# A change to a kernel

A Trainium2 kernel in raw Bass. Each change is traced through the code before it is run; then its result is given, and at the end why.

## The inputs

From the reference program:

~~~python
D_MODEL = 1024
BATCH = 1
SEQ = 128
DEPTH = 2
DEC_BATCH = 1
DEC_SEQ = 256
PAST_LEN = 128
GRID_W = 64
POS_BASE = 10000.0
N_MIXERS = 2
N_LAYERS_A = (DEPTH + 1) // 2
N_LAYERS_B = DEPTH // 2
N_DIR = 2
CHUNK = 64
HA = 8
DKA = 128
DVA = 128
CONV_K = 3
HB = 8
DKB = 128
DVB = 128
N_EXPERTS = 16
N_GROUPS = 4
EXP_PER_GROUP = N_EXPERTS // N_GROUPS
TOP_K = 2
D_FF = 512
EPS = 1e-6
PA = 2 * HA * DKA + 2 * HA * DVA + 2 * N_DIR * HA
CONV_CH = 2 * HA * DKA + HA * DVA
PB = 2 * HB * DKB + 2 * HB * DVB + 2 * N_DIR * HB
kernel_name = "bidir_gdn_mlstm_prefix_diffusion_step"
~~~

The reference program's inputs, by name, type and shape:

~~~text
x_prompt: float32 [1, 128, 1024]
x_sample: float32 [1, 256, 1024]
state_gdn_S: float32 [1, 1, 2, 8, 128, 128]
state_mlstm_C: float32 [1, 1, 2, 8, 128, 128]
state_mlstm_n: float32 [1, 1, 2, 8, 128]
state_mlstm_m: float32 [1, 1, 2, 8]
c: float32 [1, 1024]
c_ctx: float32 [1024]
ada_w: float32 [2, 1024, 6144]
ada_b: float32 [2, 6144]
norm1_g: float32 [2, 1024]
norm2_g: float32 [2, 1024]
gdn_w_in: float32 [1, 1024, 4128]
gdn_conv_w: float32 [1, 3, 3072]
gdn_a_log: float32 [1, 2, 8]
gdn_dt_bias: float32 [1, 2, 8]
gdn_norm_g: float32 [1, 128]
gdn_w_out: float32 [1, 1024, 1024]
mlstm_w_in: float32 [1, 1024, 4128]
mlstm_gate_b: float32 [1, 2, 2, 8]
mlstm_norm_g: float32 [1, 128]
mlstm_w_out: float32 [1, 1024, 1024]
router_w: float32 [1024, 16]
router_bias: float32 [16]
exp_w_gate: float32 [2, 16, 1024, 512]
exp_w_up: float32 [2, 16, 1024, 512]
exp_w_down: float32 [2, 16, 512, 1024]
final_norm_g: float32 [1024]
~~~

## The kernel

This version passes the check below. Parts that the changes do not touch are left out, as marked.

~~~python
from contextlib import ExitStack
import concourse.bass as bass
import numpy as np
from concourse import mybir
F32 = mybir.dt.float32
I32 = mybir.dt.int32
U32 = mybir.dt.uint32
ALU = mybir.AluOpType
ACT = mybir.ActivationFunctionType
AX_X = mybir.AxisListType.X
P = 128
D = 1024
KD = D // P
T_PROMPT = 128
T_SAMPLE = 256
T = T_PROMPT + T_SAMPLE
NT = T // P
DEPTH = 2
H = 8
N_DIR = 2
# ... lines 21 to 27 left out
FF = 512
# ... lines 29 to 32 left out
LEVELS = 6
SLOT = 4096
ADA_BLOCKS = DEPTH * 6 * D // 512
# ... lines 36 to 39 left out
C_ID = 0
# ... lines 41 to 57 left out
    same = (j // CHUNK) == (i // CHUNK)
    for d in range(N_DIR):
        before = (j <= i) if d == 0 else (j >= i)
        c[:, C_INCL + d * P:C_INCL + (d + 1) * P] = same & before
        for lev in range(LEVELS):
# ... lines 63 to 92 left out
    def __init__(self, eng, sem, base=0, turn=None, per=0):
        self.eng, self.sem, self.base, self.turn, self.per, self.n = eng, sem, base, turn, per, 0
# ... lines 95 to 100 left out
def wait_turn(eng, sem, value, held, held_value):
    if not isinstance(value, int):
        value = eng.snap(eng.to_reg(value))
    eng.wait_ge(held, held_value)
    eng.wait_ge(sem, value)
def program(nc, a):
    with ExitStack() as ctx:
        def sb(name, shape, dt=F32):
            return ctx.enter_context(nc.sbuf_tensor(name, shape, dt))
        def sem(name):
            return ctx.enter_context(nc.semaphore(name))
        def dram(name, shape, dt=F32):
            return nc.dram_tensor(name, shape, dt, kind="Internal").ap()
        bank = ctx.enter_context(nc.psum_tensor("bank", [P, 8, 512], F32))
        slot = sb("slot", [P, 6, SLOT])
        const = sb("const", [P, C_ALL])
        xT = sb("xT", [P, KD, T])
        hnT = sb("hnT", [P, KD, T])
        yT = sb("yT", [P, KD, T])
        mod = sb("mod", [P, DEPTH, 6, KD, 2])
        gain = sb("gain", [P, 2 * DEPTH, KD, 2])
        norm_g = sb("norm_g", [P, 2 * DEPTH + 1, KD])
# ... lines 123 to 128 stand in the diff
        router = sb("router", [P, KD, E])
        router_b = sb("router_b", [P, E])
# ... lines 131 to 137 stand in the diff
            lo = at[0]
            at[0] += n
            assert at[0] <= SCR, at[0]
            return scr[:, lo:lo + n]
        def units(x):
# ... lines 143 to 148 stand in the diff
        gate_z = take(T)
        square = take(2 * T).rearrange("p (s t) -> p s t", s=2)
# ... lines 151 to 160 left out
        Dm = slot[:, 5, 0:NU * P]
        DT = slot[:, 5, NU * P:2 * NU * P]
        X = slot[:, 5, 2 * NU * P:3 * NU * P]
        nwT = slot[:, 5, 3 * NU * P:4 * NU * P]
        kbT = slot[:, 5, 4 * NU * P:5 * NU * P]
        LT = slot[:, 1, 0:NU * P]
        qnT = slot[:, 1, NU * P:NU * P + T]
# ... lines 168 to 174 stand in the diff
        hn_d = [dram(f"hn_d{i}", [T, D]) for i in range(DEPTH)]
        list_d = [dram(f"list_d{i}", [N_PASSES * P, 2]) for i in range(DEPTH)]
        out_d = [dram(f"out_d{i}", [2 * T, D]) for i in range(DEPTH)]
        ident = const[:, C_ID:C_ID + P]
        ones = const[:, C_ONES:C_ONES + P]
        eps_col = const[:, C_EPS:C_EPS + 1]
        incl = const[:, C_INCL:C_INCL + N_DIR * P].rearrange("p (d i) -> p d i", d=N_DIR)
        def level_mask(lev):
# ... lines 183 to 196 stand in the diff
        hn_scaled = sem("hn_scaled")
        hn_ready = sem("hn_ready")
# ... lines 199 to 201 left out
        rows_out = sem("rows_out")
        cols_mm = sem("cols_mm")
        cols_ready = sem("cols_ready")
        wout_in = sem("wout_in")
        delta_mm = sem("delta_mm")
# ... lines 207 to 212 stand in the diff
                nc.scalar.activation(yT[:, k, :], xT[:, k, :], ACT.Square).then_inc(sq_ready, 1)
            act.wait_ge(ss_ready, n + 1)
# ... lines 215 to 218 left out
            if n < 2 * DEPTH:
                layer, sub = n // 2, n % 2
                for k in range(KD):
                    act.wait_ge(hn_scaled, 2 * (n * KD + k + 1))
                    for g, lo, hi in SPANS:
                        nc.scalar.activation(hnT[:, k, lo:hi], hnT[:, k, lo:hi], ACT.Identity,
                                             bias=mod[:, layer, 3 * sub, k, g:g + 1]).then_inc(hn_ready, 1)
# ... lines 226 to 238 left out
        def residual_dve(dve, n):
            layer, sub = n // 2, n % 2
            for c in range(KD):
                dve.wait_ge(delta_mm, n * KD + c + 1)
                for g, lo, hi in SPANS:
                    nc.vector.scalar_tensor_tensor(
                        out=xT[:, c, lo:hi], in0=bank[:, c, lo:hi], scalar=mod[:, layer, 3 * sub + 2, c, g:g + 1],
                        in1=xT[:, c, lo:hi], op0=ALU.mult, op1=ALU.add).then_inc(moved, 1)
# ... lines 247 to 278 left out
        def gdn_gates_act(act):
# ... lines 280 to 284 left out
            nc.scalar.activation(W[2], W[1], ACT.Ln, bias=ones[0:R, 0:1]).then_inc(gate_act, 1)
            nc.scalar.activation(row_bias[:, 4:5], row_bias[:, 0:1], ACT.Exp).then_inc(gate_act, 1)
            nc.scalar.activation(W[3], bank[0:R, 1, 0:T], ACT.Exp, scale=-1.0).then_inc(gate_act, 1)
# ... lines 288 to 291 left out
            nc.scalar.activation(cols.rearrange("p q t r -> p (q t r)")[:, 0:4 * NT * R],
                                 bank[:, 2, 0:4 * NT * R], ACT.Copy).then_inc(cols_ready, 1)
        def gdn_gates_dve(dve, step):
            dve.wait_ge(gate_mm, 1)
            nc.vector.tensor_scalar(W[0], bank[0:R, 0, 0:T], row_bias[:, 1:2], None, ALU.add).then_inc(gate_dve, 1)
# ... lines 297 to 310 left out
        def mlstm_gates_act(act):
# ... lines 312 to 316 left out
            nc.scalar.activation(W[3], W[2], ACT.Ln, bias=ones[0:R, 0:1]).then_inc(gate_act, 1)
# ... lines 318 to 322 left out
            nc.scalar.activation(cols.rearrange("p q t r -> p (q t r)")[:, 0:2 * NT * R],
                                 bank[:, 2, 0:2 * NT * R], ACT.Copy).then_inc(cols_ready, 1)
        A0, G0 = 7, 3
        def mlstm_gates_dve(dve, step):
            dve.wait_ge(gate_mm, 2)
            step(nc.vector.tensor_scalar(W[0], bank[0:R, 0, 0:T], row_bias[:, 2:3], None, ALU.add))
            nc.vector.tensor_scalar(W[1], bank[0:R, 1, 0:T], row_bias[:, 3:4], None, ALU.add).then_inc(gate_dve, 1)
# ... lines 330 to 366 left out
        g_w = sem("g_w")
# ... lines 368 to 397 left out
        g_ssb = sem("g_ssb")
        g_o = sem("g_o")
# ... lines 400 to 405 stand in the diff
            kind, d, _ = CHAINS[ch]
            if kind == "s":
# ... lines 408 to 421 left out
        def gdn_pe(pe):
# ... lines 423 to 428 stand in the diff
                    mm.then_inc(g_proj, 1)
# ... lines 430 to 433 left out
                for t in range(NT):
                    mm = nc.tensor.transpose(bank[:, 4, t * P:(t + 1) * P], qkv[:, 2, t * P:(t + 1) * P], ident)
                mm.then_inc(g_tr, 1)
                pe.wait_ge(g_qk, h * 2 + 2)
# ... lines 438 to 443 stand in the diff
                    mm = nc.tensor.matmul(bank[:, 6 + u // NT, t * P:(t + 1) * P], knT[:, t * P:(t + 1) * P],
                                          kbT[:, u * P:(u + 1) * P], start=True, stop=True)
                mm.then_inc(g_kk, 1)
                for t in range(NT):
# ... lines 448 to 453 stand in the diff
                    for t in range(NT):
                        u = g * NT + t
                        mm = nc.tensor.transpose(bank[:, 4 + g, t * P:(t + 1) * P], DT[:, u * P:(u + 1) * P], ident)
                    mm.then_inc(g_ips, 1)
                for lev in range(1, LEVELS):
                    pe.wait_ge(g_lev, h * 5 + lev)
                    for g in range(N_DIR):
                        pe.wait_ge(g_inv, h * 14 + 2 * lev + g + 1)
# ... lines 462 to 466 left out
                    for g in range(N_DIR):
                        pe.wait_ge(g_x, h * 10 + 2 * (lev - 1) + g + 1)
                        for t in range(NT):
                            us = slice((g * NT + t) * P, (g * NT + t + 1) * P)
                            if lev < LEVELS - 1:
                                nc.tensor.matmul(bank[:, 4 + g, t * P:(t + 1) * P], DT[:, us], X[:, us],
                                                 start=True, stop=True)
# ... lines 474 to 479 stand in the diff
                        us = slice((g * NT + t) * P, (g * NT + t + 1) * P)
# ... lines 481 to 493 left out
                for j in range(4):
                    now = [x for x in STEPS if x[1] == j]
                    for ch, _, v, _ in now:
# ... lines 497 to 500 left out
                        if j > 0:
                            pe.wait_ge(g_ssb, h * 10 + STATE_AT[(ch, j - 1)] + 1)
# ... lines 503 to 518 left out
                    for ch, _, v, s in now:
# ... lines 520 to 525 left out
                        if j % 2 == 1:
# ... lines 527 to 536 stand in the diff
                    act.wait_ge(g_proj, h * 4 + s + 1)
                    nc.scalar.activation(qkv[:, s, :], bank[:, s, 0:T], ACT.Identity,
                                         scale=conv_w[:, bass.ds(h, 1), 1, s]).then_inc(g_mid, 1)
# ... lines 540 to 552 left out
                act.wait_ge(cols_ready, 1)
                nc.scalar.activation(hcol[:, :, :].rearrange("p q (d t) -> p q t d", d=N_DIR),
                                     cols[:, :, :, :].rearrange("p q t (d h) -> p q t d h", h=H)[:, :, :, :, bass.ds(h, 1)]
                                     .rearrange("p q t d h -> p q t (d h)"), ACT.Copy).then_inc(g_col, 1)
# ... lines 557 to 560 left out
                for g in range(N_DIR):
                    act.wait_ge(g_ips, h * 22 + g + 1)
                    nc.scalar.activation(Dm[:, g * T:(g + 1) * T], bank[:, 4 + g, 0:T], ACT.Copy).then_inc(g_inv, 1)
                for lev in range(1, LEVELS):
# ... lines 565 to 570 stand in the diff
                                         scale=-1.0).then_inc(g_w2, 1)
                for ch, j, v, _ in STEPS:
# ... lines 573 to 576 left out
                    nc.scalar.activation(vnew[r:r + CHUNK, u * P:(u + 1) * P], bank[r:r + CHUNK, CHAIN_BANK[ch], 0:P],
                                         ACT.Copy).then_inc(g_vsb, 1)
                act.wait_ge(g_o, h * 2 + 1)
                nc.scalar.activation(square[:, 0, :], bank[:, 2, 0:T], ACT.Square).then_inc(g_ors, 1)
                act.wait_ge(g_o, h * 2 + 2)
                nc.scalar.activation(rs[:, 0, :], bank[:, 3, 0:T], ACT.Ln, bias=eps_col,
                                     scale=1.0 / P).then_inc(g_ors, 1)
                act.wait_ge(g_ors, h * 3 + 2)
                nc.scalar.activation(rs[:, 0, :], rs[:, 0, :], ACT.Exp, scale=-0.5).then_inc(g_ors, 1)
        def gdn_dve(dve):
            with dve.Fori(0, H) as h:
# ... lines 588 to 616 left out
                for g in range(N_DIR):
                    v3 = DT[:, g * T:(g + 1) * T].rearrange("p (t i) -> p t i", t=NT)
                    nc.vector.scalar_tensor_tensor(out=v3, in0=v3, scalar=-1.0,
                                                   in1=ident.unsqueeze(1).to_broadcast([P, NT, P]),
                                                   op0=ALU.mult, op1=ALU.add).then_inc(g_inv, 1)
# ... lines 622 to 633 left out
                nc.vector.tensor_tensor(dirs(AT), bank[:, 2, 0:T].unsqueeze(1).to_broadcast([P, N_DIR, T]), dirs(EM),
                                        ALU.mult).then_inc(g_at, 1)
                for lev in range(1, LEVELS):
                    for g in range(N_DIR):
                        gs = slice(g * T, (g + 1) * T)
                        dve.wait_ge(g_ips, h * 22 + 2 + 4 * (lev - 1) + 2 + g + 1)
                        if lev < LEVELS - 1:
# ... lines 641 to 646 stand in the diff
                    kind, d, cs = CHAINS[ch]
# ... lines 648 to 653 left out
                    if old is None:
                        nc.vector.tensor_copy(new, src).then_inc(g_ssb, 1)
                    else:
                        if j == 0:
                            dve.wait_ge(g_state, h * 16 + 16)
                        else:
                            dve.wait_ge(g_ssb, h * 10 + STATE_AT[(ch, j - 1)] + 1)
                        nc.vector.scalar_tensor_tensor(out=new, in0=old, scalar=decay_b[:, end:end + 1], in1=src,
                                                       op0=ALU.mult, op1=ALU.add).then_inc(g_ssb, 1)
# ... lines 663 to 673 stand in the diff
            with pool.Fori(0, H) as h:
                pool.wait_ge(g_col, h * 2 + 2)
                em4 = EM.rearrange("p (d t i) -> p d t i", d=N_DIR, t=NT)
                nc.gpsimd.tensor_tensor(em4, rows_b[:, 0, :, :].rearrange("p d (t i) -> p d t i", t=NT),
                                        hcol[:, 0, :].rearrange("p (d t o) -> p d t o", d=N_DIR, o=1)
                                        .to_broadcast([P, N_DIR, NT, P]), ALU.subtract).then_inc(g_arg, 1)
# ... lines 680 to 682 left out
                nc.gpsimd.tensor_tensor(em4, em4, incl.rearrange("p d (o i) -> p d o i", o=1)
                                        .to_broadcast([P, N_DIR, NT, P]), ALU.mult).then_inc(g_em, 1)
                pool.wait_ge(g_lt, h + 1)
                for lev in range(1, LEVELS):
                    nc.gpsimd.tensor_tensor(
                        levT[:, lev - 1, :].rearrange("p (d t i) -> p d t i", d=N_DIR, t=NT),
                        LT.rearrange("p (d t i) -> p d t i", d=N_DIR, t=NT),
                        level_mask(lev).to_broadcast([P, N_DIR, NT, P]), ALU.mult).then_inc(g_lev, 1)
                nc.gpsimd.tensor_tensor(dirs(qdT), qnT.unsqueeze(1).to_broadcast([P, N_DIR, T]), dirs(decay_b),
                                        ALU.mult).then_inc(g_qd, 1)
# ... lines 693 to 698 stand in the diff
                    sp.dma_start(rows_b[:, q, :, :], src.to_broadcast([P, N_DIR, T])).then_inc(g_rows, 16)
                src = a["gdn_S"].rearrange("(d h) k v -> h k d v", d=N_DIR)[bass.ds(h, 1)]
                sp.dma_start(Ss[:, :, 0, :], src.rearrange("a k d v -> (a k) d v")).then_inc(g_state, 16)
            def store(h):
# ... lines 703 to 719 stand in the diff
        def wout_pe(pe, layer):
            pe.wait_ge(wout_in, 16 * (layer + 1))
            w = slot[:, 2:4, :].rearrange("p s n -> p (s n)").rearrange("p (h n) -> p h n", h=H)
            for c in range(KD):
                for h in range(H):
                    mm = nc.tensor.matmul(bank[:, c, 0:T], w[:, h, c * P:(c + 1) * P], yT[:, h, :],
                                          start=(h == 0), stop=(h == H - 1))
# ... lines 727 to 755 left out
        at[0] = 0
# ... lines 757 to 861 left out
        def mlstm_dve(dve):
            with dve.Fori(0, H) as h:
# ... lines 864 to 875 left out
                for ch, j, s in MCH:
# ... lines 877 to 887 left out
                    else:
                        if j > 0:
                            dve.wait_ge(m_ssb, h * 10 + STATE_AT[(ch, j - 1)] + 1)
                        nc.vector.scalar_tensor_tensor(out=new, in0=old[:, 0:A1], scalar=mrows[:, 1, d, end:end + 1],
                                                       in1=src, op0=ALU.mult, op1=ALU.add).then_inc(m_ssb, 1)
# ... lines 893 to 900 left out
                nc.vector.tensor_tensor(hs, hd[:, 0:T], hd[:, T:2 * T], ALU.add).then_inc(m_h, 1)
# ... lines 902 to 911 left out
        def mlstm_pool(pool):
            with pool.Fori(0, H) as h:
# ... lines 914 to 923 left out
                nc.gpsimd.tensor_tensor(em4, em4, incl.rearrange("p d (o i) -> p d o i", o=1)
                                        .to_broadcast([P, N_DIR, NT, P]), ALU.mult).then_inc(m_em, 1)
# ... lines 926 to 928 left out
        def mlstm_sync(sp):
            def weights(h):
                sp.dma_start(slot[:, 0, :], a["mlstm_w"][bass.ds(h, 1), :, :].rearrange("a p n -> p (a n)")).then_inc(m_w, 16)
            def rows_and_states(h):
                for q in range(3):
                    src = rows_d[1, q].rearrange("(d h) t -> h d t", d=N_DIR)[bass.ds(h, 1), :, :]
                    sp.dma_start(mrows[:, q, :, :], src.to_broadcast([P, N_DIR, T])).then_inc(m_rows, 16)
                src = a["mlstm_C"].rearrange("(d h) k v -> h k d v", d=N_DIR)[bass.ds(h, 1)]
                sp.dma_start(Cs[:, :, 0, 0:A1], src.rearrange("a k d v -> (a k) d v")).then_inc(m_state, 16)
            def store(h):
                wait_turn(sp, m_ssb, h * 10 + 10, rows_out, 80)
# ... lines 940 to 942 left out
            sp.wait_ge(rows_out, 80)
            rows_and_states(0)
            with sp.Fori(0, H - 1) as h:
                wait_turn(sp, m_proj, h * 4 + 4, rows_out, 80)
                weights(h + 1)
                store(h)
                wait_turn(sp, m_h, h + 1, rows_out, 80)
                rows_and_states(h + 1)
            store(H - 1)
        at[0] = 0
        htok = take(2 * D).rearrange("p (s n) -> p s n", s=2)
        XG = take(2 * D).rearrange("p (s n) -> p s n", s=2)
        xgT = take(D)
        sl = take(FF)
        hid = take(FF)
        hidT = take(FF)
        ysb = take(D)
# ... lines 960 to 991 left out
        e_listed = [sem(f"e_listed{i}") for i in range(DEPTH)]
        e_list_in = sem("e_list_in")
        e_lt = sem("e_lt")
        e_expl = sem("e_expl")
# ... lines 996 to 1002 stand in the diff
        w_down = [slot[:, 4, :].rearrange("p (k n) -> p k n", k=KF), slot[:, 3, :].rearrange("p (k n) -> p k n", k=KF)]
# ... lines 1004 to 1039 left out
        def route_act(act, layer):
            for t in range(NT):
# ... lines 1042 to 1044 left out
                for b in range(2):
                    nc.scalar.activation(htok[:, t % 2, b * 512:(b + 1) * 512], bank[:, 2 * (t % 2) + b, :],
                                         ACT.Copy).then_inc(e_tok, 1)
            act.wait_ge(e_shift, layer + 1)
            nc.scalar.activation(rt[0], rt[0], ACT.Exp).then_inc(e_prob, 1)
        def route_dve(dve, layer, step):
# ... lines 1051 to 1098 left out
            TT(rt[6], rt[4], rt[5], ALU.add).then_inc(e_count, 1)
# ... lines 1100 to 1136 left out
            nc.vector.tensor_copy(expl[:, :, 0:N_PASSES], bank[:, 7, 0:2 * N_PASSES].rearrange("p (k n) -> p k n", k=2))\
                .then_inc(e_expl, 1)
# ... lines 1139 to 1145 left out
        def moe_pe(pe, layer, n):
            e = moe[layer]
# ... lines 1148 to 1155 stand in the diff
                        mm = nc.tensor.matmul(bank[:, b, :], xgT[:, k * P:(k + 1) * P], w[:, k, :],
                                              start=(k == 0), stop=(k == KD - 1))
                    mm.then_inc(e["up"], 1)
# ... lines 1159 to 1164 left out
            def down(p, par):
                pe.wait_ge(e["ht"], p + 1)
                pe.wait_ge(e[f"d_in{par}"], loads(p, par, 16))
                for b in range(2):
# ... lines 1169 to 1172 left out
                    mm.then_inc(e["y_ps"], 1)
            def turn_hidden(p):
                pe.wait_ge(e["hid"], p + 1)
                for k in range(KF):
# ... lines 1177 to 1184 stand in the diff
            turn_hidden(0)
            with pe.Fori(1, n - 1, 2) as p:
# ... lines 1187 to 1200 left out
            down(n - 1, 1)
        def moe_act(act, layer, n):
# ... lines 1203 to 1216 stand in the diff
            tokens(0)
            gate(0)
            tokens(1)
            hidden(0)
            with act.Fori(1, n - 1) as p:
# ... lines 1222 to 1228 left out
            out(n - 1)
        def moe_dve(dve, layer, n):
# ... lines 1231 to 1237 stand in the diff
                nc.vector.tensor_tensor(hid, sl, bank[:, 1, :], ALU.mult).then_inc(e["hid"], 1)
# ... lines 1239 to 1245 stand in the diff
            with dve.Fori(1, n - 1) as p:
                product(p)
# ... lines 1248 to 1252 left out
        def moe_start_pool(pool, layer):
            pool.wait_ge(e_place, 2 * layer + 1)
            pool.wait_ge(list_clear, 16 * DEPTH)
# ... lines 1256 to 1262 left out
            pool.wait_ge(e_expl, layer + 1)
            for t in range(NT):
                pool.wait_ge(e_hn_out[t], 16 * (layer + 1))
        def moe_pool(pool, layer, n):
            e = moe[layer]
            def gather(p, par, idx_count):
                nc.gpsimd.tensor_copy(gidx[:, par:par + 1], expl[:, 0, bass.ds(p, 1)]).then_inc(e["idx"], 1)
                wait_turn(pool, e["idx"], idx_count, e_expl, layer + 1)
                nc.gpsimd.indirect_dma_start(XG[:, par, :], None, hn_d[layer],
                                             bass.IndirectOffsetOnAxis(ap=gidx[:, par:par + 1], axis=0),
                                             bounds_check=T - 1, oob_is_err=False).then_inc(e[f"got{par}"], 16)
# ... lines 1274 to 1281 stand in the diff
                pool.sem_inc(e["y_free"], 1)
            pool.sem_inc(e["y_free"], 1)
            gather(0, 0, 1)
            gather(1, 1, 2)
            with pool.Fori(0, n - 2, 2) as p:
                wait_turn(pool, e["xp"], p + 1, e_expl, layer + 1)
                gather(p + 2, 0, p * 2 + 3)
                scatter(p, p * 2 + 4)
                wait_turn(pool, e["xp"], p + 2, e_expl, layer + 1)
# ... lines 1291 to 1294 left out
        def moe_weights(sp, layer):
# ... lines 1296 to 1299 left out
            def gate_up(x, par):
                for dst, name in ((w_gate, "w_g"), (w_up, "w_u")):
                    sp.dma_start(dst[par].rearrange("p k f -> p (k f)"),
                                 a[name][bass.ds(x, 1)].rearrange("a p n -> (a p) n")).then_inc(e[f"gu_in{par}"], 16)
            def down(x, par):
                sp.dma_start(w_down[par].rearrange("p k n -> p (k n)"),
                             a["w_d"][bass.ds(x, 1)].rearrange("a p n -> (a p) n")).then_inc(e[f"d_in{par}"], 16)
# ... lines 1307 to 1312 left out
        def moe_sync(sp, layer, n):
            e, expert, gate_up, down = moe_weights(sp, layer)
            sp.wait_ge(e["up"], 2)
            gate_up(layer * E + 2, 0)
            with sp.Fori(1, n - 3, 2) as p:
                x = [expert(p + i) for i in range(1, 4)]
                wait_turn(sp, e["up"], p * 2 + 2, e_place, 2 * layer + 2)
                gate_up(x[1], 1)
                wait_turn(sp, e["y_ps"], p * 2, e_place, 2 * layer + 2)
                down(x[0], 0)
                wait_turn(sp, e["up"], p * 2 + 4, e_place, 2 * layer + 2)
                gate_up(x[2], 0)
                wait_turn(sp, e["y_ps"], p * 2 + 2, e_place, 2 * layer + 2)
                down(x[1], 1)
            wait_turn(sp, e["up"], n * 2 - 4, e_place, 2 * layer + 2)
            x = [expert(n - 2), expert(n - 1)]
            gate_up(x[1], 1)
            wait_turn(sp, e["y_ps"], n * 2 - 6, e_place, 2 * layer + 2)
            down(x[0], 0)
            wait_turn(sp, e["y_ps"], n * 2 - 4, e_place, 2 * layer + 2)
            down(x[1], 1)
            wait_turn(sp, e["up"], n * 2, e_place, 2 * layer + 2)
            wait_turn(sp, e["y_free"], n + 1, e_place, 2 * layer + 2)
# ... lines 1336 to 1338 left out
        def combine_dve(dve, layer, step):
            dve.wait_ge(e_yk, 32 * (layer + 1))
            for t in range(NT):
                step(nc.vector.tensor_scalar(yk[:, 0, t, :], yk[:, 0, t, :], g_tok_k[0][:, t:t + 1], None, ALU.mult))
                nc.vector.scalar_tensor_tensor(out=yk[:, 0, t, :], in0=yk[:, 1, t, :], scalar=g_tok_k[1][:, t:t + 1],
                                               in1=yk[:, 0, t, :], op0=ALU.mult, op1=ALU.add).then_inc(e_comb, 1)
# ... lines 1345 to 1357 left out
        def _(sp):
            for i in range(6):
                sp.dma_start(slot[:, i, :], a["ada_w"][i]).then_inc(ada_in[i], 16)
                if i == 0:
                    for name, dst in LOADS:
# ... lines 1363 to 1381 stand in the diff
            route_sync(sp, 0)
            lists_sync(sp, 0)
            moe_sync(sp, 0, passes(sp, 0))
            sp.wait_ge(gate_dve, G0 + 2)
            sp.dma_start(rows_d[1, 0], W[11]).then_inc(rows_out, 16)
            sp.wait_ge(gate_act, A0 + 6)
            sp.dma_start(rows_d[1, 1], W[15]).then_inc(rows_out, 16)
            sp.dma_start(rows_d[1, 2], W[16]).then_inc(rows_out, 16)
# ... lines 1390 to 1396 left out
            sp.dma_start(a["o_m"], m_fin[:, 2:3]).then_inc(stored, 16)
            sp.wait_ge(hn_scaled, 2 * KD * (2 * DEPTH + 1))
            sp.dma_start(a["o_y"], hnT[:, :, :]).then_inc(stored, 16)
            sp.wait_ge(stored, 32)
            sp.wait_ge(g_stored, 16 * H)
            sp.wait_ge(m_stored, 16 * H)
# ... lines 1403 to 1427 stand in the diff
                    pe.wait_ge(cols_ready, 2)
                    mlstm_pe(pe)
                wout_pe(pe, layer)
                pe.wait_ge(moved, moved_after(2 * layer + 1))
                block_norm_pe(pe, 2 * layer + 1)
                route_pe(pe, layer)
# ... lines 1434 to 1441 stand in the diff
        @block.scalar
        def _(act):
            act.wait_ge(const_in, 16 * CONST_DMAS)
# ... lines 1445 to 1456 stand in the diff
            moe_act(act, 1, passes(act, 1))
            block_norm_act(act, 4, moved_after(4))
        @block.vector
# ... lines 1460 to 1483 stand in the diff
            route_dve(dve, 0, step)
# ... lines 1485 to 1501 left out
        def _(pool):
            nc.gpsimd.memset(far_f[:, :], float(FAR)).then_inc(far_out, 1)
# ... lines 1504 to 1509 stand in the diff
            moe_pool(pool, 1, passes(pool, 1))
_OUTS = [("o_y", (P, KD, T)), ("o_S", (N_DIR * H, P, P)), ("o_C", (N_DIR * H, P, P + 1)), ("o_m", (N_DIR * H, 1))]
def laid_out(v):
    f = np.ascontiguousarray
    x = np.concatenate([v["x_prompt"][0], v["x_sample"][0]], 0)
    def heads(w):
        w = w[0][:, :4 * D].reshape(KD, P, 4, H, P)
# ... lines 1517 to 1521 left out
    norms = np.stack([v["norm1_g"][0], v["norm2_g"][0], v["norm1_g"][1], v["norm2_g"][1], v["final_norm_g"]])
# ... lines 1523 to 1563 left out
~~~

## The check

Each version is built for the chip and then run in the instruction-level simulator with its race detector on. The run must end, and the outputs must be finite and agree with the reference within bounds. A version can fail by a data race, a semaphore race, a deadlock, NaN or inf, wrong values, a read of memory that it has not written, or a refusal by the build. The simulator fills memory that was never written with NaN and refuses most reads of bytes that still belong to an earlier tile. The race detector takes semaphore waits and drains, with what follows from them, as order. Queue order serves between TensorE's matmuls and transposes, except in the row-tile case below; on another engine it does not order a compute instruction's write after an earlier compute instruction's read, whatever the distance. It also counts as data races, when nothing orders them, two engines on one PSUM bank and 32-partition quadrant, reads included; two matmuls from different row tiles of one tiling mode into one bank and quadrant; and two Pool instructions in which different Q7 cores both read or both write the same 16 partitions, the cores being counted from each operand's start partition. A wait on an engine's compute instruction covers its earlier compute instructions. Most reads of SBUF or PSUM bytes last written under another tensor's name are refused, padding included.

## Change 1, to the kernel above

~~~diff
--- before.py
+++ after.py
@@ -123,6 +123,7 @@
         ada_b = sb("ada_b", [P, DEPTH * 6 * KD])
         cond = sb("cond", [P, KD, 2])
         rs = sb("rs", [P, 2, T])
+        ada_rows = sb("ada_rows", [2, 4, 512])
         head_g = sb("head_g", [P, DEPTH])
         conv_w = sb("conv_w", [P, H, 3, 3])
         w_gates = sb("w_gates", [P, DEPTH, KD, 2 * N_DIR * H])
@@ -131,7 +132,7 @@
         row_bias = sb("row_bias", [N_DIR * H, 5])
         cols = sb("cols", [P, 4, NT, N_DIR * H])
         hcol = sb("hcol", [P, 4, NU])
-        SCR = 13200
+        SCR = 11520
         scr = sb("scr", [P, SCR])
         at = [0]
         def take(n, where=None):
@@ -143,6 +144,7 @@
             return x.rearrange("p (u i) -> p u i", u=NU)
         def dirs(x):
             return x.rearrange("p (d t) -> p d t", d=N_DIR)
+        WORK_AT = 2 * N_DIR * T
         rows_b = take(2 * N_DIR * T).rearrange("p (q d t) -> p q d t", q=2, d=N_DIR)
         decay_b = take(N_DIR * T)
         qkv = take(3 * T).rearrange("p (s t) -> p s t", s=3)
@@ -168,7 +170,7 @@
         knT = slot[:, 1, NU * P + T:NU * P + 2 * T]
         tmpT = slot[:, 1, NU * P + 2 * T:NU * P + 3 * T]
         R = N_DIR * H
-        work = [slot[0:R, 1 + 3 * (i // 10), (i % 10) * T:(i % 10 + 1) * T] for i in range(20)]
+        work = [scr[0:R, WORK_AT + i * T:WORK_AT + (i + 1) * T] for i in range(20)]
         small = sb("small", [R, 8, NC])
         m_fin = sb("m_fin", [R, 3])
         rows_d = dram("rows_d", [DEPTH, 3, R, T])
@@ -183,14 +185,13 @@
             m = const[:, C_LEV + lev * N_DIR * P:C_LEV + (lev + 1) * N_DIR * P]
             return m.rearrange("p (d o i) -> p d o i", d=N_DIR, o=1)
         const_in = sem("const_in")
-        x_in = sem("x_in")
         dve_step = sem("dve_step")
-        act_step = sem("act_step")
         ada_in = [sem(f"ada_in{i}") for i in range(6)]
+        ada_rows_sb = sem("ada_rows_sb")
+        ada_turned = sem("ada_turned")
         cond_ready = sem("cond_ready")
         ada_used = sem("ada_used")
         mod_ready = sem("mod_ready")
-        x_ready = sem("x_ready")
         sq_ready = sem("sq_ready")
         ss_ready = sem("ss_ready")
         rs_ready = sem("rs_ready")
@@ -207,6 +208,42 @@
         moved = sem("moved")
         stored = sem("stored")
         n_static = {"dve": 0, "act": 0}
+        GROUP = 4
+        mod_blocks = mod.rearrange("p l s (x j) c -> p (l s x) j c", j=4)
+        ada_b_blocks = ada_b[:, :].rearrange("p (b j) -> p b j", j=4)
+        ADA_SLOT = (0, 1, 2, 3, 4, 5, 2, 3)
+        def ada_product(out, w):
+            w = w.rearrange("p (k n) -> p k n", k=KD)
+            for k in range(KD):
+                mm = nc.tensor.matmul(out, cond[:, k, :], w[:, k, :], start=(k == 0), stop=(k == KD - 1))
+            return mm
+        def ada_products_pe(pe, g):
+            for i in range(GROUP):
+                b = g * GROUP + i
+                pe.wait_ge(ada_in[ADA_SLOT[b]], 32 if b >= 6 else 16)
+                ada_product(bank[0:2, 4 + i, :], slot[:, ADA_SLOT[b], :]).then_inc(ada_used, 1)
+        def ada_turn_pe(pe, g):
+            for i in range(GROUP):
+                pe.wait_ge(ada_rows_sb, g * GROUP + i + 1)
+                for j in range(4):
+                    mm = nc.tensor.transpose(bank[:, 3, (i * 4 + j) * 2:(i * 4 + j + 1) * 2],
+                                             ada_rows[:, i, j * P:(j + 1) * P], ident[0:2, 0:2])
+            mm.then_inc(ada_turned, 1)
+        def ada_group_dve(dve, g):
+            for i in range(GROUP):
+                dve.wait_ge(ada_used, g * GROUP + i + 1)
+                nc.vector.tensor_copy(ada_rows[:, i, :], bank[0:2, 4 + i, :]).then_inc(ada_rows_sb, 1)
+            dve.wait_ge(ada_turned, g + 1)
+            bs = slice(g * GROUP, (g + 1) * GROUP)
+            nc.vector.tensor_tensor(mod_blocks[:, bs], bank[:, 3, 0:GROUP * 8].rearrange("p (b j c) -> p b j c", b=GROUP, j=4),
+                                    ada_b_blocks[:, bs].unsqueeze(3).to_broadcast([P, GROUP, 4, 2]),
+                                    ALU.add).then_inc(mod_ready, 1)
+        def gains_dve(step, norms):
+            for n in norms:
+                layer, sub = n // 2, n % 2
+                step(nc.vector.tensor_scalar(gain[:, n], mod[:, layer, 3 * sub + 1], 1.0, None, ALU.add))
+                step(nc.vector.tensor_tensor(gain[:, n], gain[:, n],
+                                             norm_g[:, n, :].unsqueeze(2).to_broadcast([P, KD, 2]), ALU.mult))
         def block_norm_act(act, n, after):
             act.wait_ge(moved, after)
             for k in range(KD):
@@ -400,6 +437,11 @@
         g_ors = sem("g_ors")
         g_y = sem("g_y")
         g_dve = sem("g_dve")
+        g_ada_in = [sem(f"g_ada_in{i}") for i in range(2)]
+        g_ada = sem("g_ada")
+        g_ada_sb = sem("g_ada_sb")
+        g_ada_tr = sem("g_ada_tr")
+        g_mod = sem("g_mod")
         CHAINS = (("s", 0, (2, 3, 4, 5)), ("s", 1, (5, 4, 3, 2)), ("p", 0, (0, 1)), ("p", 1, (1, 0)))
         CHAIN_BANK = (0, 1, 6, 7)
         def state_of(ch, j):
@@ -423,6 +465,8 @@
             with pe.Fori(0, H) as h:
                 pe.wait_ge(g_w, h * 16 + 16)
                 for s in range(4):
+                    if s == 2:
+                        pe.wait_ge(g_y, h * 2 + 2)
                     for k in range(KD):
                         mm = nc.tensor.matmul(bank[:, s, 0:T], slot[:, 0, (k * 4 + s) * P:(k * 4 + s + 1) * P],
                                               hnT[:, k, :], start=(k == 0), stop=(k == KD - 1))
@@ -438,6 +482,8 @@
                 for t in range(NT):
                     mm = nc.tensor.transpose(bank[:, 5, t * P:(t + 1) * P], knT[:, t * P:(t + 1) * P], ident)
                 mm.then_inc(g_tr, 1)
+                pe.wait_ge(g_ada_in[0], h * 16 + 16)
+                ada_product(bank[0:2, 3, :], slot[:, 2, :]).then_inc(g_ada, 1)
                 pe.wait_ge(g_kb, h + 1)
                 for u in range(NU):
                     t = u % NT
@@ -448,6 +494,8 @@
                     mm = nc.tensor.matmul(bank[:, 2, t * P:(t + 1) * P], knT[:, t * P:(t + 1) * P],
                                           qnT[:, t * P:(t + 1) * P], start=True, stop=True)
                 mm.then_inc(g_kk, 1)
+                pe.wait_ge(g_ada_in[1], h * 16 + 16)
+                ada_product(bank[32:34, 3, :], slot[:, 3, :]).then_inc(g_ada, 1)
                 pe.wait_ge(g_tok, h + 1)
                 for g in range(N_DIR):
                     pe.wait_ge(g_inv, h * 14 + g + 1)
@@ -474,6 +522,13 @@
                             mm = nc.tensor.matmul(bank[:, 6 + g, t * P:(t + 1) * P], X[:, us], DT[:, us],
                                                   start=True, stop=True)
                         mm.then_inc(g_ips, 1)
+                    if lev == LEVELS - 2:
+                        wait_turn(pe, g_ada_sb, h * 2 + 2, mod_ready, 2)
+                        for i in range(2):
+                            for j in range(4):
+                                mm = nc.tensor.transpose(bank[:, 3, (i * 4 + j) * 2:(i * 4 + j + 1) * 2],
+                                                         ada_rows[:, i, j * P:(j + 1) * P], ident[0:2, 0:2])
+                        mm.then_inc(g_ada_tr, 1)
                 for g in range(N_DIR):
                     pe.wait_ge(g_inv, h * 14 + 12 + g + 1)
                     for t in range(NT):
@@ -527,10 +582,10 @@
                             mm = into_output(vnew[:, u * P:(u + 1) * P], AT[:, u * P:(u + 1) * P],
                                              (c // 2) * P, (c // 2 + 1) * P)
                 mm.then_inc(g_o, 1)
+                pe.wait_ge(g_mod, h + 1)
                 pe.wait_ge(g_ors, h * 3 + 1)
                 nc.tensor.matmul(bank[:, 3, 0:T], ones, square[:, 0, :], start=True, stop=True).then_inc(g_o, 1)
-                pe.wait_ge(g_ors, h * 3 + 2)
-                pe.wait_ge(g_y, h * 2 + 2)
+                pe.wait_ge(g_ssb, h * 10 + 10)
         def gdn_act(act):
             with act.Fori(0, H) as h:
                 for s in range(3):
@@ -565,6 +620,10 @@
                     for g in range(N_DIR):
                         act.wait_ge(g_ips, h * 22 + 2 + 4 * (lev - 1) + g + 1)
                         nc.scalar.activation(X[:, g * T:(g + 1) * T], bank[:, g, 0:T], ACT.Copy).then_inc(g_x, 1)
+                    if lev in (1, 2):
+                        i = lev - 1
+                        act.wait_ge(g_ada, h * 2 + 2)
+                        nc.scalar.activation(ada_rows[:, i, :], bank[32 * i:32 * i + 2, 3, :], ACT.Copy).then_inc(g_ada_sb, 1)
                 for g in range(N_DIR):
                     act.wait_ge(g_wps, h * 2 + g + 1)
                     nc.scalar.activation(nwT[:, g * T:(g + 1) * T], bank[:, 4 + g, 0:T], ACT.Copy,
@@ -641,6 +700,11 @@
                             nc.vector.tensor_tensor(Dm[:, gs], Dm[:, gs], bank[:, 4 + g, 0:T], ALU.subtract)
                         nc.vector.tensor_tensor(DT[:, gs], DT[:, gs], bank[:, 6 + g, 0:T],
                                                 ALU.subtract).then_inc(g_inv, 1)
+                dve.wait_ge(g_ada_tr, h + 1)
+                bs = bass.ds(h * 2 + 2 * GROUP, 2)
+                nc.vector.tensor_tensor(mod_blocks[:, bs], bank[:, 3, 0:16].rearrange("p (b j c) -> p b j c", b=2, j=4),
+                                        ada_b_blocks[:, bs].unsqueeze(3).to_broadcast([P, 2, 4, 2]),
+                                        ALU.add).then_inc(g_mod, 1)
                 for ch, j, _, s in STEPS:
                     if s is None:
                         continue
@@ -663,11 +727,11 @@
                 dve.wait_ge(g_ors, h * 3 + 3)
                 nc.vector.scalar_tensor_tensor(out=tmpT, in0=bank[:, 2, 0:T], scalar=head_g[:, 0:1], in1=rs[:, 0, :],
                                                op0=ALU.mult, op1=ALU.mult).then_inc(g_y, 1)
-                dve.wait_ge(g_y, h * 2 + 1)
+                dve.wait_ge(g_y, h * 2 + 3)
                 nc.vector.tensor_tensor(yT[:, bass.ds(h, 1), :].rearrange("p a t -> p (a t)"), tmpT, gate_z,
                                         ALU.mult).then_inc(g_y, 1)
                 dve.wait_ge(g_stored, h * 16 + 16)
-                dve.wait_ge(g_y, h * 2 + 2)
+                dve.wait_ge(g_y, h * 2 + 4)
                 assert step.n == GDN_DVE
         g_stored = sem("g_stored")
         def gdn_pool(pool):
@@ -693,6 +757,9 @@
         def gdn_sync(sp):
             def weights(h):
                 sp.dma_start(slot[:, 0, :], a["gdn_w"][bass.ds(h, 1), :, :].rearrange("a p n -> p (a n)")).then_inc(g_w, 16)
+            def modulations(b, i):
+                sp.dma_start(slot[:, 2 + i, :], a["ada_w"][bass.ds(b, 1)].rearrange("a p n -> (a p) n"))\
+                    .then_inc(g_ada_in[i], 16)
             def rows_and_states(h):
                 for q in range(2):
                     src = rows_d[0, q].rearrange("(d h) t -> h d t", d=N_DIR)[bass.ds(h, 1), :, :]
@@ -703,17 +770,24 @@
                 wait_turn(sp, g_ssb, h * 10 + 10, rows_out, 32)
                 dst = a["o_S"].rearrange("(d h) k v -> h k d v", d=N_DIR)[bass.ds(h, 1)]
                 sp.dma_start(dst.rearrange("a k d v -> (a k) d v"), Sp[:, :, 1, :]).then_inc(g_stored, 16)
-            weights(0)
             sp.wait_ge(rows_out, 32)
             rows_and_states(0)
+            for i in range(2):
+                sp.wait_ge(ada_used, 7 + i)
+                modulations(2 * GROUP + i, i)
             with sp.Fori(0, H - 1) as h:
                 wait_turn(sp, g_proj, h * 4 + 4, rows_out, 32)
                 weights(h + 1)
+                for i in range(2):
+                    wait_turn(sp, g_ada, h * 2 + 1 + i, rows_out, 32)
+                    modulations(h * 2 + 2 * GROUP + 2 + i, i)
                 store(h)
                 wait_turn(sp, g_o, h * 2 + 1, rows_out, 32)
                 wait_turn(sp, g_em, h + 1, rows_out, 32)
                 wait_turn(sp, g_kb, h + 1, rows_out, 32)
                 rows_and_states(h + 1)
+            sp.wait_ge(g_ada, 2 * H)
+            wout_sync(sp, 0)
             store(H - 1)
         def wout_sync(sp, layer):
             sp.dma_start(slot[:, 2:4, :], a["w_out"][layer].rearrange("p (s n) -> p s n", s=2)).then_inc(wout_in, 16)
@@ -996,7 +1070,7 @@
         e_yk = sem("e_yk")
         e_comb = sem("e_comb")
         PASS = ("gu_in0", "gu_in1", "d_in0", "d_in1", "got0", "got1", "put", "idx", "xp",
-                "xga", "xgd", "up", "silu", "hid", "ht_ps", "ht", "y_ps", "ya", "yd", "y_free")
+                "xg", "up", "silu", "hid", "ht_ps", "ht", "y_ps", "y_sb", "y_free")
         moe = [{name: sem(f"e{layer}_{name}") for name in PASS} for layer in range(DEPTH)]
         w_gate = [slot[:, 0, :].rearrange("p (k f) -> p k f", k=KD), slot[:, 5, :].rearrange("p (k f) -> p k f", k=KD)]
         w_up = [slot[:, 1, :].rearrange("p (k f) -> p k f", k=KD), slot[:, 2, :].rearrange("p (k f) -> p k f", k=KD)]
@@ -1148,8 +1222,7 @@
             def loads(q, par, each):
                 return (q + 1 if par else q + 2) * (each // 2)
             def gate_up(p, par):
-                pe.wait_ge(e["xga"], p + 1)
-                pe.wait_ge(e["xgd"], p + 1)
+                pe.wait_ge(e["xg"], 2 * p + 2)
                 pe.wait_ge(e[f"gu_in{par}"], loads(p, par, 32))
                 for b, w in ((0, w_gate[par]), (1, w_up[par])):
                     for k in range(KD):
@@ -1177,8 +1250,7 @@
                     mm = nc.tensor.transpose(bank[:, 4, k * P:(k + 1) * P], hid[:, k * P:(k + 1) * P], ident)
                 mm.then_inc(e["ht_ps"], 1)
             def outputs_taken(p):
-                pe.wait_ge(e["ya"], p + 1)
-                pe.wait_ge(e["yd"], p + 1)
+                pe.wait_ge(e["y_sb"], 2 * p + 2)
             turn_tokens(0, 0)
             gate_up(0, 0)
             turn_tokens(1, 1)
@@ -1203,14 +1275,14 @@
             e = moe[layer]
             def tokens(p):
                 act.wait_ge(e["xp"], p + 1)
-                nc.scalar.activation(xgT[:, 0:512], bank[:, 2, :], ACT.Copy).then_inc(e["xga"], 1)
+                nc.scalar.activation(xgT[:, 0:512], bank[:, 2, :], ACT.Copy).then_inc(e["xg"], 1)
             def gate(p):
                 act.wait_ge(e["up"], 2 * p + 1)
                 nc.scalar.activation(sl, bank[:, 0, :], ACT.Silu).then_inc(e["silu"], 1)
             def out(p):
                 act.wait_ge(e["y_ps"], 2 * p + 1)
                 act.wait_ge(e["y_free"], p + 1)
-                nc.scalar.activation(ysb[:, 0:512], bank[:, 5, :], ACT.Copy).then_inc(e["ya"], 1)
+                nc.scalar.activation(ysb[:, 0:512], bank[:, 5, :], ACT.Copy).then_inc(e["y_sb"], 1)
             def hidden(p):
                 act.wait_ge(e["ht_ps"], p + 1)
                 nc.scalar.activation(hidT, bank[:, 4, :], ACT.Copy).then_inc(e["ht"], 1)
@@ -1231,7 +1303,7 @@
             e = moe[layer]
             def tokens(p):
                 dve.wait_ge(e["xp"], p + 1)
-                nc.vector.tensor_copy(xgT[:, 512:1024], bank[:, 3, :]).then_inc(e["xgd"], 1)
+                nc.vector.tensor_copy(xgT[:, 512:1024], bank[:, 3, :]).then_inc(e["xg"], 1)
             def product(p):
                 dve.wait_ge(e["up"], 2 * p + 2)
                 dve.wait_ge(e["silu"], p + 1)
@@ -1239,7 +1311,7 @@
             def out(p):
                 dve.wait_ge(e["y_ps"], 2 * p + 2)
                 dve.wait_ge(e["y_free"], p + 1)
-                nc.vector.tensor_copy(ysb[:, 512:1024], bank[:, 6, :]).then_inc(e["yd"], 1)
+                nc.vector.tensor_copy(ysb[:, 512:1024], bank[:, 6, :]).then_inc(e["y_sb"], 1)
             tokens(0)
             product(0)
             tokens(1)
@@ -1274,8 +1346,7 @@
             def scatter(p, idx_count):
                 nc.gpsimd.tensor_copy(sidx[:, :], expl[:, 1, bass.ds(p, 1)]).then_inc(e["idx"], 1)
                 wait_turn(pool, e["idx"], idx_count, e_expl, layer + 1)
-                wait_turn(pool, e["ya"], p + 1, e_expl, layer + 1)
-                wait_turn(pool, e["yd"], p + 1, e_expl, layer + 1)
+                wait_turn(pool, e["y_sb"], p * 2 + 2, e_expl, layer + 1)
                 nc.gpsimd.indirect_dma_start(out_d[layer], bass.IndirectOffsetOnAxis(ap=sidx[:, 0:1], axis=0),
                                              ysb, None, bounds_check=2 * T - 1, oob_is_err=False).then_inc(e["put"], 16)
                 wait_turn(pool, e["put"], p * 16 + 16, e_expl, layer + 1)
@@ -1363,19 +1434,17 @@
                         sp.dma_start(dst, a[name]).then_inc(const_in, 16)
                     sp.dma_start(router_b[:, :], a["router_b"].to_broadcast([P, E])).then_inc(const_in, 16)
                     sp.dma_start(m_fin[:, 1:2], a["mlstm_m"]).then_inc(const_in, 16)
-            with sp.Fori(0, ADA_BLOCKS // 6 - 1) as b:
-                for i in range(6):
-                    wait_turn(sp, ada_used, b * 6 + i + 1, ada_used, 1)
-                    sp.dma_start(slot[:, i, :], a["ada_w"][bass.ds(b * 6 + 6 + i, 1)].rearrange("a p n -> (a p) n"))\
-                        .then_inc(ada_in[i], 16)
-            sp.wait_ge(ada_used, ADA_BLOCKS)
+            sp.wait_ge(ada_used, 1)
+            sp.dma_start(slot[:, 0, :], a["gdn_w"][0]).then_inc(g_w, 16)
+            for b in (6, 7):
+                sp.wait_ge(ada_used, ADA_SLOT[b] + 1)
+                sp.dma_start(slot[:, ADA_SLOT[b], :], a["ada_w"][b]).then_inc(ada_in[ADA_SLOT[b]], 16)
             sp.wait_ge(far_out, 1)
             for layer in range(DEPTH):
                 sp.dma_start(list_d[layer].rearrange("(p n) k -> p (n k)", p=P), far_f[:, :]).then_inc(list_clear, 16)
             sp.wait_ge(gate_dve, 2)
             sp.dma_start(rows_d[0, 0], W[7]).then_inc(rows_out, 16)
             sp.dma_start(rows_d[0, 1], W[8]).then_inc(rows_out, 16)
-            wout_sync(sp, 0)
             gdn_sync(sp)
             sp.wait_ge(delta_mm, KD)
             moe_first_sync(sp, 0)
@@ -1403,25 +1472,20 @@
         @block.tensor
         def _(pe):
             pe.wait_ge(cond_ready, 1)
-            with pe.Fori(0, ADA_BLOCKS // 6) as b:
-                for i in range(6):
-                    pe.wait_ge(ada_in[i], b * 16 + 16)
-                    w = slot[:, i, :].rearrange("p (k n) -> p k n", k=KD)
-                    for j in range(4):
-                        for k in range(KD):
-                            mm = nc.tensor.matmul(bank[:, 0, bass.ds(b * 48 + (i * 4 + j) * 2, 2)],
-                                                  w[:, k, j * P:(j + 1) * P], cond[:, k, :],
-                                                  start=(k == 0), stop=(k == KD - 1))
-                    mm.then_inc(ada_used, 1)
-            pe.wait_ge(mod_ready, 1)
+            ada_products_pe(pe, 0)
+            ada_turn_pe(pe, 0)
             for layer in range(DEPTH):
                 block_norm_pe(pe, 2 * layer)
                 gates_pe(pe, layer)
                 if layer == 0:
+                    ada_products_pe(pe, 1)
                     pe.wait_ge(gate_dve, 3)
                     columns_pe(pe, (W[7], W[8], W[12], W[11]))
                     pe.wait_ge(cols_ready, 1)
+                    ada_turn_pe(pe, 1)
+                    pe.wait_ge(mod_ready, 2)
                     gdn_pe(pe)
+                    pe.wait_ge(g_y, 2 * H + 2)
                 else:
                     pe.wait_ge(gate_act, A0 + 6)
                     columns_pe(pe, (W[8], W[17]))
@@ -1434,8 +1498,7 @@
                 n = passes(pe, layer)
                 pe.wait_ge(e_expl, layer + 1)
                 moe_pe(pe, layer, n)
-                pe.wait_ge(moe[layer]["ya"], n)
-                pe.wait_ge(moe[layer]["yd"], n)
+                pe.wait_ge(moe[layer]["y_sb"], n * 2)
                 combine_pe(pe, layer)
                 pe.wait_ge(moved, moved_after(2 * layer + 2))
             block_norm_pe(pe, 2 * DEPTH)
@@ -1445,12 +1508,14 @@
             nc.scalar.activation(cond[:, :, :], cond[:, :, :], ACT.Silu).then_inc(cond_ready, 1)
             block_norm_act(act, 0, MOVED_X)
             gdn_gates_act(act)
+            act.wait_ge(rows_out, 32)
             gdn_act(act)
             block_norm_act(act, 1, moved_after(1))
             route_act(act, 0)
             moe_act(act, 0, passes(act, 0))
             block_norm_act(act, 2, moved_after(2))
             mlstm_gates_act(act)
+            act.wait_ge(rows_out, 80)
             mlstm_act(act)
             block_norm_act(act, 3, moved_after(3))
             route_act(act, 1)
@@ -1460,24 +1525,20 @@
         def _(dve):
             step = Chain(dve, dve_step)
             dve.wait_ge(const_in, 16 * CONST_DMAS)
-            nc.vector.memset(m_fin[:, 0:1], 0.0)
+            nc.vector.memset(m_fin[:, 0:1], 0.0).then_inc(g_y, 2)
             nc.vector.tensor_tensor(xT[:, :, T_PROMPT:T], xT[:, :, T_PROMPT:T], hnT[:, :, 0:T_SAMPLE],
                                     ALU.add).then_inc(moved, 1)
-            dve.wait_ge(ada_used, ADA_BLOCKS)
-            n_mod = DEPTH * 6 * KD
-            nc.vector.tensor_tensor(mod.rearrange("p l s k c -> p (l s k) c"),
-                                    bank[:, 0, 0:2 * n_mod].rearrange("p (n c) -> p n c", c=2),
-                                    ada_b[:, :].unsqueeze(2).to_broadcast([P, n_mod, 2]), ALU.add).then_inc(mod_ready, 1)
+            ada_group_dve(dve, 0)
             dve.wait_ge(mod_ready, 1)
             dve.wait_ge(moved, 1)
-            for n in range(2 * DEPTH):
-                layer, sub = n // 2, n % 2
-                step(nc.vector.tensor_scalar(gain[:, n], mod[:, layer, 3 * sub + 1], 1.0, None, ALU.add))
-                step(nc.vector.tensor_tensor(gain[:, n], gain[:, n],
-                                             norm_g[:, n, :].unsqueeze(2).to_broadcast([P, KD, 2]), ALU.mult))
+            gains_dve(step, (0,))
             block_norm_dve(dve, 0)
             gdn_gates_dve(dve, step)
+            ada_group_dve(dve, 1)
+            dve.wait_ge(mod_ready, 2)
             gdn_dve(dve)
+            dve.wait_ge(g_mod, H)
+            gains_dve(step, range(1, 2 * DEPTH))
             residual_dve(dve, 0)
             dve.wait_ge(moved, moved_after(1))
             block_norm_dve(dve, 1)
@@ -1504,6 +1565,8 @@
             gdn_pool(pool)
             moe_start_pool(pool, 0)
             moe_pool(pool, 0, passes(pool, 0))
+            pool.wait_ge(cols_ready, 2)
+            pool.wait_ge(rows_out, 80)
             nc.gpsimd.memset(v_aug[:, :, P:VA], 1.0).then_inc(m_ones, 1)
             mlstm_pool(pool)
             moe_start_pool(pool, 1)
~~~

### Trace

1. The diff, in order.
 - `ada_rows` [2,4,512] is new; `SCR` drops 13200→11520; `work` moves from slots 1 and 4 into `scr[0:R, 1536:9216]`.
 - Semaphores `x_in`, `act_step`, `x_ready` go; `ada_rows_sb`, `ada_turned`, `g_ada_in[2]`, `g_ada`, `g_ada_sb`, `g_ada_tr`, `g_mod` come.
 - Helpers compute modulation as rows in banks 4–7 and turn them into bank 3: blocks 0–7 up front, two blocks per GDN head afterwards.
 - `gdn_pe`: a `g_y` wait before s=2, two products in bank 3, a turn at level 4, a `g_mod` wait; the closing waits become `g_ssb`.
 - `gdn_act` copies rows at levels 1 and 2; `gdn_dve` adds into `mod`; the `g_y` counts shift by 2.
 - `gdn_sync` loads slots 2 and 3; `wout_sync(0)` moves to its end.
 - MoE: `xga`/`xgd` become `xg`, `ya`/`yd` become `y_sb`.
 - Engine programs: `rows_out` waits on ACT and Pool, gains split, `then_inc(g_y, 2)`.

2. Block numbering. `ADA_BLOCKS` is 2*6*1024/512 = 24. `mod_blocks` has 2*6*2 = 24 blocks of 4 chunks. Groups 0 and 1 give 0–7. Heads give `h*2 + 8` and +9: h=0 8,9; h=3 14,15; h=7 22,23. Norm 0 needs shift and scale of layer 0, blocks 0–3, which are group 0. Residual 0 needs blocks 4,5, in group 1. `gains_dve(step, range(1, 4))` follows `dve.wait_ge(g_mod, H)`. All blocks are written before their reads.

3. Slot loads. SP loads blocks 0–5 into slots 0–5. `ada_used` ≥1 precedes `gdn_w[0]` into slot 0. Blocks 6,7 wait for `ADA_SLOT[b] + 1` = 3 and 4, then refill slots 2 and 3; PE waits for 32 on those semaphores. Blocks 8,9 wait for `ada_used` 7 and 8. In the SP loop, h=0 waits `g_ada` 1 and 2 and loads 10,11; h=6 waits 13,14 and loads 22,23. PE waits `g_ada_in[i]` at `h*16+16`, with one load in flight per semaphore. `sp.wait_ge(g_ada, 16)` precedes w_out into slots 2–3. `g_w` receives 1+7 loads. These counts agree.

4. Up-front PSUM use. Group 0 writes quadrant 0 of banks 4–7; DVE copies each after `ada_used`; PE turns after `ada_rows_sb` i+1, so banks 4–7 are free afterwards. DVE reads bank 3 after `ada_turned` 1. Can PE refill bank 3 too early? The group-1 turn follows `gates_pe` and `cols_ready` 1, and `gate_dve` 3 comes from DVE work behind `dve.wait_ge(mod_ready, 1)`. Closed, apart from the bank of `block_norm_pe(0)`, whose lines are left out. DVE rewrites `ada_rows` after its own `ada_turned` 1 wait, so that write after read is ordered.

5. Is there a cycle? PE issues the group-1 products before waiting `gate_dve` 3; DVE finishes its gates before waiting `ada_used` 5. `cols_ready` 1 needs columns only. SP reaches blocks 6,7 before `gate_dve` 2. No cycle shows.

6. Operand legality. The product has stationary `cond[:, k, :]` (2 columns), moving 512 fp32, output 2 partitions × one bank. `bank[32:34, 3, :]` starts at column tile 32; the Trainium skill's TensorE page ties the column tile to an output start of 0/32/64/96, so this is legal. The transposes take [2,128] with a 2×2 identity into [128,2]. The ACT copy reads partition 32 and writes partition 0; both are quadrant starts. The `mod` add has one PSUM input and three free dims of 2, 4, 2, and the Pool products already carry three.

7. Bank 3 inside head h. Projection s=3 fills it, then the first product overwrites quadrant 0 after PE has passed `g_qk` h*2+2. The reader of the s=3 projection is in left-out lines, so its order against `g_qk` cannot be quoted. The second product uses quadrant 1 while ACT still waits `g_ada` h*2+2, so no reader overlaps. ACT copies both at levels 1 and 2; PE turns after `g_ada_sb` h*2+2; DVE reads after `g_ada_tr` h+1; PE's `ones` matmul waits `g_mod` h+1. The next head's projection s=3 follows `g_y`, which comes after ACT's `Ln` read. `ada_rows` is rewritten only after `g_ada` 2h+4, which PE posts behind the earlier transposes. Closed on the printed lines.

8. The `g_y` counts. The memset adds 2. Head h then makes 2h+3 and 2h+4. DVE waits h*2+3 between its two products and h*2+4 at the end. PE at head h waits h*2+2: h=0 gives 2, met by the memset; h=4 gives 10; h=7 gives 16. Before w_out PE waits 18 = 2+16. These agree.
 Is an increment of 2 allowed on a Vector instruction? The Trainium skill's overview says compute semaphores increment by 1, and the printed engine instructions elsewhere use 1. Nothing printed shows a builder check, and DMA increments already carry a value of 16. This stays a refusal risk.

9. Does dropping the closing `g_y` wait expose banks 0 and 1? The early projections s=0 and s=1 write them. Their last readers are ACT's `vnew` copies, whose results PE consumes, and DVE state updates; `g_ssb` h*10+10 covers those. Banks 2 and 3 keep `g_y`. `qkv[:, 0]` and `qkv[:, 1]` are refilled by ACT after `g_proj`, hence after `g_ssb` 10 and the earlier DVE reads it covers.

10. `work` in `scr`. Offsets 1536..9216 fit 11520 and miss `rows_b` (0..1536). They overlap `decay_b`, `qkv` and later areas. W[7] and W[8] are read by DMA until `rows_out` 32; `gdn_act` now waits for that, and PE's column reads end before `cols_ready` 1. Pool's `EM` waits `g_col`, posted by ACT after the wait. For mLSTM, ACT waits 80 = 5 DMAs, and Pool waits `cols_ready` 2 and 80 before the `v_aug` memset. SP waits 80 before `rows_and_states(0)`. The early DVE writes of both mixers are in left-out lines. The bytes stay under the one name `scr`.

11. Merged MoE counts. Can ACT's `xg` of pass p+1 replace DVE's of pass p in `2p+2`? ACT needs `xp` p+2 from `turn_tokens(p+1)`. For p=0 the printed order is `gate_up(0, 0)` and then `turn_tokens(1, 1)`, so `xg` has already reached 2. The loop body is left out, but banks 2 and 3 need the same order there.
 For `y_sb`, `out(p+1)` needs `y_free` p+2. Pool posts that after scatter p, which waits `p*2 + 2`. Pass 0: value 2, then `y_free` 2. The last wait is 2n. Each wait therefore needs every increment made so far, so none can stand in for another.

12. Space. `ada_rows` adds 8192 B and `scr` gives back 6720 B, a growth of 1472 B. The total cannot be formed, nor can the left-out `take` sums against 11520. Semaphores: 8 added; 3+4 removed; net +1, with the total unseen.

13. Weighing. No printed line gives a certain fault. Residual risks are the increment of 2, the space and semaphore totals, and unseen DVE writes into `scr` under a pending DMA. The riskiest new access is the product into bank 3 beside the other users of that bank; across heads `pe.wait_ge(g_y, h * 2 + 2)` closes it, and within the head `pe.wait_ge(g_mod, h + 1)` holds the later `ones` matmul behind DVE's read. The forecast is a pass.

Verdict before the run: it passes the check (chance of passing: 75 in 100).

### Result

The version passed the check.

## Why change 1 passed

A near version failed with a data race:

~~~text
PsumBankConflict: PSUM bank conflict (core 0): PE WRITE(bank) and the earlier PE WRITE(bank) both use PSUM bank 3, partitions 0-31, and nothing orders them: the earlier instruction is PE instruction #36 and engine PE is only synchronized with PE instructions through #16. PSUM collision: two Tensor Engine matmuls from different row tiles (stationary operands at SBUF partitions 0 and 32, tiling mode 32x128) write the same PSUM bank quadrant (partitions 0-127 and 0-127) without ordering. The PE array runs different row tiles of one tiling mode concurrently; on trn2 this is NRT error 1004 (PSUM_COLLISION) at 4 or more fp32 columns per matmul and silently wrong sums at 1-2 columns.
[cut]
~~~

From that version to this one (the hunks that bear on the fault; 3 others are left out):

~~~diff
--- before.py
+++ after.py
@@ -124,5 +124,5 @@
         cond = sb("cond", [P, KD, 2])
         rs = sb("rs", [P, 2, T])
-        ada_rows = sb("ada_rows", [34, 2, 512])
+        ada_rows = sb("ada_rows", [2, 4, 512])
         head_g = sb("head_g", [P, DEPTH])
         conv_w = sb("conv_w", [P, H, 3, 3])
@@ -213,6 +213,4 @@
         ada_b_blocks = ada_b[:, :].rearrange("p (b j) -> p b j", j=4)
         ADA_SLOT = (0, 1, 2, 3, 4, 5, 2, 3)
-        def ada_place(i):
-            return slice(32 * (i % 2), 32 * (i % 2) + 2), i // 2
         def ada_product(out, w):
             w = w.rearrange("p (k n) -> p k n", k=KD)
@@ -224,18 +222,16 @@
                 b = g * GROUP + i
                 pe.wait_ge(ada_in[ADA_SLOT[b]], 32 if b >= 6 else 16)
-                ada_product(bank[ada_place(i)[0], 4 + i, :], slot[:, ADA_SLOT[b], :]).then_inc(ada_used, 1)
+                ada_product(bank[0:2, 4 + i, :], slot[:, ADA_SLOT[b], :]).then_inc(ada_used, 1)
         def ada_turn_pe(pe, g):
             for i in range(GROUP):
                 pe.wait_ge(ada_rows_sb, g * GROUP + i + 1)
-                rows, half = ada_place(i)
                 for j in range(4):
                     mm = nc.tensor.transpose(bank[:, 3, (i * 4 + j) * 2:(i * 4 + j + 1) * 2],
-                                             ada_rows[rows, half, j * P:(j + 1) * P], ident[rows, rows])
+                                             ada_rows[:, i, j * P:(j + 1) * P], ident[0:2, 0:2])
             mm.then_inc(ada_turned, 1)
         def ada_group_dve(dve, g):
             for i in range(GROUP):
                 dve.wait_ge(ada_used, g * GROUP + i + 1)
-                rows, half = ada_place(i)
-                nc.vector.tensor_copy(ada_rows[rows, half, :], bank[rows, 4 + i, :]).then_inc(ada_rows_sb, 1)
+                nc.vector.tensor_copy(ada_rows[:, i, :], bank[0:2, 4 + i, :]).then_inc(ada_rows_sb, 1)
             dve.wait_ge(ada_turned, g + 1)
             bs = slice(g * GROUP, (g + 1) * GROUP)
@@ -528,10 +524,9 @@
                         mm.then_inc(g_ips, 1)
                     if lev == LEVELS - 2:
-                        pe.wait_ge(g_ada_sb, h * 2 + 2)
+                        wait_turn(pe, g_ada_sb, h * 2 + 2, mod_ready, 2)
                         for i in range(2):
-                            rows, half = ada_place(i)
                             for j in range(4):
                                 mm = nc.tensor.transpose(bank[:, 3, (i * 4 + j) * 2:(i * 4 + j + 1) * 2],
-                                                         ada_rows[rows, half, j * P:(j + 1) * P], ident[rows, rows])
+                                                         ada_rows[:, i, j * P:(j + 1) * P], ident[0:2, 0:2])
                         mm.then_inc(g_ada_tr, 1)
                 for g in range(N_DIR):
@@ -627,7 +622,7 @@
                         nc.scalar.activation(X[:, g * T:(g + 1) * T], bank[:, g, 0:T], ACT.Copy).then_inc(g_x, 1)
                     if lev in (1, 2):
-                        rows, half = ada_place(lev - 1)
+                        i = lev - 1
                         act.wait_ge(g_ada, h * 2 + 2)
-                        nc.scalar.activation(ada_rows[rows, half, :], bank[rows, 3, :], ACT.Copy).then_inc(g_ada_sb, 1)
+                        nc.scalar.activation(ada_rows[:, i, :], bank[32 * i:32 * i + 2, 3, :], ACT.Copy).then_inc(g_ada_sb, 1)
                 for g in range(N_DIR):
                     act.wait_ge(g_wps, h * 2 + g + 1)
~~~

The easiest break was the small transposes that turn modulation rows into PSUM bank 3. In the near version `ada_rows` was [34, 2, 512], and `ada_place` put odd blocks at partitions 32–33. Its transposes therefore took stationary operands `ada_rows[rows, half, ...]` at SBUF partitions 0 and 32 in turn, two row tiles of one tiling mode, all writing `bank[:, 3, ...]` across partitions 0–127. The message names exactly that: stationary operands at partitions 0 and 32, mode 32x128, bank 3, nothing ordering them. The deciding rule is in the check text and on the PSUM page: queue order does not serve across different row tiles of one tiling mode that write one bank and quadrant.

This version makes `ada_rows` [2, 4, 512] and reads `ada_rows[:, i, j * P:(j + 1) * P]` with `ident[0:2, 0:2]`, so every such transpose starts at partition 0 and shares one row tile. The in-head product may still go to `bank[32:34, 3, :]`: that is a different column tile, and its stationary `cond[:, k, :]` spans all 128 partitions. ACT brings those rows back with `bank[32 * i:32 * i + 2, 3, :]` into partitions 0–1.

Instruction #36 is likely one of the transposes in `ada_turn_pe`; the message does not name the line.

On a chip. No chip run of this version is shown, and a pass in the simulator leaves that open.

The trace in hindsight. The forecast was right. Step 6 came nearest: it found that "The transposes take [2,128] with a 2×2 identity" and checked output column tiles, but it never asked whether the transposes share a row tile, which is where the near version fell. Step 12 counts "8 added; 3+4 removed; net +1", and the count is right. Added are `ada_rows_sb`, `ada_turned`, two `g_ada_in`, `g_ada`, `g_ada_sb`, `g_ada_tr`, `g_mod`, which is 8; removed are `x_in`, `act_step`, `x_ready`, which is 3; `PASS` merges 4 names into 2 and so loses 2 in each of 2 layers, which is 4. That recount confirms net +1. The pass settles, for build and simulator, `then_inc(g_y, 2)`, the space and semaphore totals, and the `scr` overlap. Steps 4, 7, 10 and 11 rested partly on left-out lines.

To carry over. When small matmuls or transposes of one tiling mode share a PSUM bank and quadrant, check that their stationary operands start in the same row tile or that a wait or an explicit drain orders them, since TensorE queue order does not order different row tiles of one tiling mode.
